# Mixer block of convolution, mLSTM, differential attention and feed-forward with layer norms

A Trainium2 kernel in Tile, and a series of changes to it. Each change is traced through the code, then its result is given.

The kernel projects the input, runs a gated convolution, a chunked mLSTM and four differential-attention heads, and applies an output projection. It then runs a squared-ReLU feed-forward whose two matrix products are split into seven block products, P1 to P7, with fp32 operands divided into high and low parts. In the down projection each half `c` of the hidden dimension takes 7 products of `GC` = 4 steps; TensorE accumulates in `abank` and `bbank`, and `gather` adds finished banks into the `accs` rows as `TO` directs. SBUF work tiles come from numbered slots that `Slots.alloc` and `Slots.free` pass round, and `down_prep` runs `AHEAD` = 3 steps ahead of the matmuls. `last_norm` normalizes each row block and stores it to `out`; the framework derives the waits between accesses to a tile from the order in which the code touches each tile.

## The inputs

The reference program's inputs, by name, type and shape:

~~~text
x: float32 [1, 1024, 1024]
w_in: float32 [1, 1024, 3080]
b_igate: float32 [1, 4]
b_fgate: float32 [1, 4]
conv_dw_w: float32 [1, 31, 256]
conv_dw_b: float32 [1, 256]
conv_ln_g: float32 [1, 256]
conv_ln_b: float32 [1, 256]
conv_pw_w: float32 [1, 256, 256]
conv_pw_b: float32 [1, 256]
ml_conv_w: float32 [1, 4, 512]
ml_conv_b: float32 [1, 512]
ml_norm_g: float32 [1, 256]
lam_q1: float32 [1, 64]
lam_k1: float32 [1, 64]
lam_q2: float32 [1, 64]
lam_k2: float32 [1, 64]
da_norm_g: float32 [1, 128]
w_out: float32 [1, 1024, 1024]
ln1_g: float32 [1, 1024]
ln1_b: float32 [1, 1024]
w_up: float32 [1, 1024, 4096]
w_down: float32 [1, 4096, 1024]
ln2_g: float32 [1, 1024]
ln2_b: float32 [1, 1024]
~~~

## The kernel

This version passes the check below. Parts that the changes do not touch are left out, as marked.

~~~python
from collections import deque
from contextlib import ExitStack, contextmanager, nullcontext
import numpy as np
import concourse.bass as bass
import concourse.tile as tile
from concourse import mybir
from concourse._compat import with_exitstack
F32 = mybir.dt.float32
F32R = mybir.dt.float32r
BF16 = mybir.dt.bfloat16
AF = mybir.ActivationFunctionType
ALU = mybir.AluOpType
AX = mybir.AxisListType
P = 128
S = 1024
D = 1024
KB = D // P
TB = S // P
FF = 4096
NFB = FF // P
NH = 4
SLOT = 1056
NSLOT = 47
NW = 9
NT = 2
NEARLY = 2
TCARGS = dict(schedule_with_timeline_sim=False)
EPS = 1e-5
ALPHA = 2.0 ** 0.25
LAMBDA_INIT = 0.2
NEG = -1e30
PC_DWW = 0
PC_DWB = 62
PC_CLG = 64
PC_CLB = 66
PC_PWB = 68
PC_MCW = 70
PC_MCB = 86
PC_MLG = 90
PC_DAG = 92
PC_LAM = 93
PC_GB = 97
PC_L1G = 105
PC_L1B = 113
PC_N = 121
class Slots:
    def __init__(self, pool, ids):
        self.pool = pool
        self.q = deque(ids)
        self.of = {}
    def alloc(self, dt, name):
        i = self.q.popleft()
        t = self.pool.tile([P, SLOT], dt, tag=f"s{i}", name=name)
        self.of[id(t)] = (i, t)
        return t
    def free(self, *ts):
        for t in ts:
            i, _ = self.of.pop(id(t))
            self.q.append(i)
    def take(self, n):
        return [self.q.popleft() for _ in range(n)]
    def give(self, ids):
        self.q.extend(ids)
class Lanes:
    def __init__(self, tc):
        self.tc = tc
        self.n = {}
    @contextmanager
    def __call__(self, k):
        tc, base = self.tc, k * 1000000
        old = tc.cur_priority
        tc.cur_priority = base + self.n.get(k, 0)
        yield
        self.n[k] = tc.cur_priority - base
        tc.cur_priority = old
@with_exitstack
def mixer_block(ctx: ExitStack, tc: tile.TileContext, a: dict, out: bass.AP):
    nc = tc.nc
    const = ctx.enter_context(tc.tile_pool(name="const", bufs=1))
    spool = ctx.enter_context(tc.tile_pool(name="slots", bufs=1))
    small = ctx.enter_context(tc.tile_pool(name="small", bufs=2))
    dram = ctx.enter_context(tc.tile_pool(name="dram", bufs=1, space=bass.MemoryType.DRAM))
    X = Slots(spool, range(0, 16))
    W = Slots(spool, range(16, 16 + NW))
    T = Slots(spool, range(16 + NW, 16 + NW + NT))
    G = Slots(spool, range(16 + NW + NT, NSLOT))
    lane = Lanes(tc)
    act, dve = nc.scalar, nc.vector
    def mm(out, lhsT, rhs, start, stop):
        return nc.tensor.matmul(out, lhsT=lhsT, rhs=rhs, start=start, stop=stop)
    def tr(out, in_, k=P):
        nc.tensor.transpose(out, in_, ident[:k, :k])
    def load(out, in_):
        nc.sync.dma_start(out=out, in_=in_)
    def move(out, in_):
        nc.sync.dma_start(out=out.bitcast(F32), in_=in_.bitcast(F32))
    act.preload_act_table_set("sigmoid_and_others")
    cst = const.tile([P, 2 * P], F32, name="cst")
    ident = cst[:, 0:P]
    tri = cst[:, P:2 * P]
    cbf = const.tile([P, 3 * P], BF16, name="cbf")
# ... lines 102 to 104 left out
    pc = const.tile([P, PC_N], F32, name="pc")
    onesr = const.tile([P, P], F32R, name="onesr")
    onesf = onesr.bitcast(F32)
    dve.memset(onesf, 1.0)
    mean256 = const.tile([P, P], F32R, name="mean256")
    dve.memset(mean256.bitcast(F32), 1.0 / 256)
    epsc = const.tile([P, 1], F32, name="epsc")
    dve.memset(epsc, EPS)
    onec = onesf[:, 0:1]
    def col(i, n=1):
        return pc[:, i:i + n]
    def split(src, hi, lo):
        act.copy(hi, src)
        dve.tensor_tensor(out=lo, in0=src, in1=hi.bitcast(F32), op=ALU.subtract)
    ydram = [dram.tile([P, S], F32, name=f"ydram{i}") for i in range(8)]
    qkdram = [[dram.tile([P, S], F32, name=f"qk{h}_{i}") for i in range(4)] for h in range(NH)]
    vdram = [[dram.tile([P, TB, 256], F32, name=f"v{p}_{i}") for i in range(2)] for p in range(2)]
    psA = ctx.enter_context(ExitStack())
    ps_mm = psA.enter_context(tc.tile_pool(name="ps_mm", bufs=2, space=bass.MemoryType.PSUM))
    ps_s = psA.enter_context(tc.tile_pool(name="ps_s", bufs=2, space=bass.MemoryType.PSUM))
    ps_t = psA.enter_context(tc.tile_pool(name="ps_t", bufs=2, space=bass.MemoryType.PSUM))
    ps_o = ps_t
    xh, xl = [], []
    def load_split(ring, src, n, ahead=True):
        with lane(1) if ahead else nullcontext():
            raw = ring.alloc(F32, "raw")
            load(raw[:, :n], src)
            h, l = ring.alloc(F32R, "hi"), ring.alloc(F32R, "lo")
            split(raw[:, :n], h[:, :n], l[:, :n])
            ring.free(raw)
        return h, l
    css = [slice(half * 512, half * 512 + 512) for half in range(2)]
    def load_x(kb):
        with lane(1):
            raw = G.alloc(F32, "xraw")
            h, l = X.alloc(F32R, "xh"), X.alloc(F32R, "xl")
            for cs in css if kb == 0 else [slice(0, S)]:
                load(raw[:, cs], a["xT"][kb][:, cs])
                split(raw[:, cs], h[:, cs], l[:, cs])
            G.free(raw)
        xh.append(h)
        xl.append(l)
    def fm_part(w, ps, half, kb):
        h, l = w
        ks, cs = slice(kb * P, kb * P + P), css[half]
        with lane(3):
            mm(ps, h[:, ks], xh[kb][:, cs], kb == 0, False)
            mm(ps, h[:, ks], xl[kb][:, cs], False, False)
            return mm(ps, l[:, ks], xh[kb][:, cs], False, kb == KB - 1)
    def proj_last(blk, consume):
        w = load_split(W, a["wfm"][blk], S)
        ps = [ps_mm.tile([P, 512], F32, name="mm") for _ in range(2)]
        for kb in range(KB):
            for half in range(2):
                fm_part(w, ps[half], half, kb)
            X.free(xh[kb], xl[kb])
        with lane(1):
            for half in range(2):
                consume(half, css[half], ps[half])
        W.free(*w)
    def proj_fm(blk, consume):
        w = load_split(W, a["wfm"][blk], S)
        for half in range(2):
            ps = ps_mm.tile([P, 512], F32, name="mm")
            for kb in range(KB):
                ins = fm_part(w, ps, half, kb)
            with lane(1):
                consume(half, css[half], ps)
        W.free(*w)
        return ins
    def proj_first(blks, consumes):
# ... lines 176 to 181 left out
            def part(cs):
                for j in range(2):
                    load(raw[j][:, cs], a["wfm"][blks[j]][:, cs])
                for j in range(2):
                    split(raw[j][:, cs], w[j][0][:, cs], w[j][1][:, cs])
# ... lines 187 to 198 left out
        s_ = ps_s.tile([P, 1024], F32, name="s")
        ps = [[ps_mm.tile([P, 512], F32, name="mm") for _ in range(2)],
# ... lines 201 to 210 left out
    def proj_tm(src, n, consume, ring=W):
        w = [load_split(ring, src[i], 4 * n) for i in range(2)]
        per = 512 // n
        for t0 in range(0, TB, per):
            ps = ps_mm.tile([P, 512], F32, name="mm")
# ... lines 216 to 229 left out
    def conv_taps(c, yp):
        acc = G.alloc(F32, "cacc")
        av = acc[:, :S]
        act.activation(av, yp[:, 30:30 + S], AF.Identity, scale=col(PC_DWW + 31 * c + 30),
                       bias=col(PC_DWB + c))
        for i in range(30):
            dve.scalar_tensor_tensor(out=av, in0=yp[:, i:i + S], scalar=col(PC_DWW + 31 * c + i),
                                     in1=av, op0=ALU.mult, op1=ALU.add)
        return acc
    def conv_in(c):
        sg = G.alloc(F32, "sg")
        def gate(half, cs, ps):
            act.activation(sg[:, cs], ps, AF.Sigmoid)
        yp = G.alloc(F32, "ypad")
        with lane(1):
            dve.memset(yp[:, 0:30], 0.0)
        def value(half, cs, ps):
            dve.tensor_tensor(out=yp[:, 30 + half * 512:30 + half * 512 + 512], in0=ps,
                              in1=sg[:, cs], op=ALU.mult)
        if c == 0:
            proj_first((0, 1), (gate, value))
        else:
            proj_fm(2, gate)
            proj_fm(3, value)
        G.free(sg)
        with lane(5):
            acc = conv_taps(c, yp)
        G.free(yp)
        return acc
    c2 = [slice(c * 512, c * 512 + 512) for c in range(2)]
    def conv_norm(acc):
        h, l, sq = G.alloc(F32R, "ch"), G.alloc(F32R, "cl"), G.alloc(F32, "csq")
        for half in range(2):
# ... lines 263 to 265 left out
            pm = ps_o.tile([P, 512], F32, name="t")
# ... lines 267 to 273 left out
            pv = ps_o.tile([P, 512], F32, name="t")
# ... lines 275 to 277 left out
            rs = small.tile([P, 512], F32, tag="ta", name="crs")
# ... lines 279 to 285 left out
    def conv_out(acc):
# ... lines 287 to 293 left out
        for half in range(2):
# ... lines 295 to 297 left out
            for m in range(2):
                po = ps_o.tile([P, 512], F32, name="t")
# ... lines 300 to 304 left out
                yc = small.tile([P, 512], F32, tag="tb", name="yc")
# ... lines 306 to 308 left out
    def exp_ln_after(ins):
        with tc.issue_after(ins.ins):
            return act.preload_act_table_set("natural_log_exp_and_others")
    gt = const.tile([P, TB, 8], F32, name="gt")
    def ml_inputs():
        vaug = [G.alloc(F32, "vaug") for _ in range(2)]
        vav = [v[:, 0:1040].rearrange("p (t h d) -> p t h d", t=4, h=4) for v in vaug]
        with lane(1):
            for v in vav:
                dve.memset(v[:, :, :, 64:65], 1.0)
        def take_v(tb, ps):
            act.copy(vav[tb // 4][:, tb % 4:tb % 4 + 2, :, 0:64],
                     ps.rearrange("p (t h d) -> p t h d", t=2, h=4))
        proj_tm(a["wmv"], 256, take_v, G)
        so = [G.alloc(F32, "so") for _ in range(2)]
        def take_o(tb, ps):
            s_ = act.activation(so[tb // 4][:, (tb % 4) * 256:(tb % 4) * 256 + 256],
                                ps[:, 0:256], AF.Sigmoid)
            if tb == TB - 1:
                exp_ln_after(s_)
            act.copy(gt[:, tb, :], ps[:, 256:264])
        proj_tm(a["wmo"], 264, take_o)
        with lane(1):
            dve.tensor_tensor(out=gt, in0=gt,
                              in1=col(PC_GB, 8).unsqueeze(1).broadcast_to([P, TB, 8]), op=ALU.add)
        return vaug, vav, so
# ... lines 335 to 339 left out
        def take_u(half, cs, ps):
            evac.append(act.copy(up[:, 3 + half * 512:3 + half * 512 + 512], ps))
# ... lines 342 to 355 left out
    @contextmanager
    def behind(*after):
        with ExitStack() as st:
            for ins in after:
                st.enter_context(tc.issue_after(ins.ins))
            yield
    def silus(after):
        with behind(*after):
            first = act.preload_act_table_set("silu_and_others")
        with tc.issue_after(first.ins):
            for c in range(2):
                y = cacc[c][:, :S]
                act.activation(y, y, AF.Silu, scale=col(PC_CLG + c), bias=col(PC_CLB + c))
            for y in mqk:
                ins = act.activation(y[:, :S], y[:, :S], AF.Silu)
        return exp_ln_after(ins)
    def gtile(name, p=P, n=32):
        return const.tile([p, n], F32, name=name)
    def v3(t):
        return t.rearrange("p (t h) -> p t h", h=4)
    def ml_gates():
# ... lines 377 to 388 left out
        pb = ps_o.tile([P, 512], F32, name="t")
# ... lines 390 to 392 left out
        pt = ps_t.tile([P, 512], F32, name="t")
# ... lines 394 to 398 left out
        pr = ps_o.tile([P, 512], F32, name="t")
# ... lines 400 to 404 left out
        def rv(o, h):
            return row[:, o:o + 32].rearrange("p (t h) -> p h t", h=4)[:, h, :]
# ... lines 407 to 414 left out
        pr2 = ps_o.tile([P, 512], F32, name="t")
# ... lines 416 to 429 left out
        pt = ps_t.tile([P, 512], F32, name="t")
# ... lines 431 to 434 left out
        nmh = const.tile([32, P], F32R, name="nmh")
        nml = const.tile([32, P], F32R, name="nml")
# ... lines 437 to 441 left out
    cst8 = const.tile([P, 2, 130], F32, name="cstate")
    dve.memset(cst8, 0.0)
    def ml_chunk(t, ins, gates, before):
# ... lines 445 to 451 left out
        ng = small.tile([2, 512], F32R, name="ng")
        move(ng[0:1, :], nmh[g4, :])
        move(ng[1:2, :], nml[g4, :])
        psi = ps_t.tile([P, 512], F32, name="t")
# ... lines 456 to 458 left out
        dt = small.tile([P, 512], F32, tag="ta", name="dt")
# ... lines 460 to 463 left out
        s1 = ps_s.tile([P, 1024], F32, name="s")
# ... lines 465 to 471 left out
        s2 = ps_s.tile([P, 1024], F32, name="s")
# ... lines 473 to 476 left out
        h1 = small.tile([P, 4, 65], F32, tag="tb", name="h1")
# ... lines 478 to 480 left out
        if t < TB - 1:
            pk = ps_o.tile([P, 512], F32, name="t")
            for hp in range(2):
                tr(pk[:, hp * P:hp * P + P], mk[hp][:, ts])
            kp = small.tile([P, 4, 64], F32, tag="tc", name="kp")
# ... lines 486 to 514 left out
        den = small.tile([P, 4], F32, name="den")
# ... lines 516 to 519 left out
        hv = small.tile([P, 4, 64], F32, tag="td", name="hv")
# ... lines 521 to 525 left out
        st = small.tile([P, 8], F32, name="st")
# ... lines 527 to 531 left out
        sq = small.tile([P, 4, 64], F32, tag="te", name="sqm")
# ... lines 533 to 538 left out
        def finish():
            py = ps_o.tile([P, 512], F32, name="t")
            yml = small.tile([P, 256], F32, tag="te", name="yml")
            for hp in range(2):
                tr(py[:, hp * P:hp * P + P], hvf[:, hp * P:hp * P + P])
            for hp in range(2):
                hs = slice(hp * P, hp * P + P)
                act.activation(yml[:, hs], py[:, hs], AF.Identity, scale=col(PC_MLG + hp))
                load(ydram[2 + hp][:, ts], yml[:, hs])
        return finish
    def lam_setup():
        lp = gtile("lp", n=2)
        dve.tensor_tensor(out=lp, in0=col(PC_LAM, 2), in1=col(PC_LAM + 2, 2), op=ALU.mult)
        pl = ps_o.tile([P, 512], F32, name="t")
        mm(pl[:, 0:2], onesf, lp, True, True)
        ins = act.activation(lp, pl[:, 0:2], AF.Exp)
        neglam = gtile("neglam", n=1)
        dve.tensor_tensor(out=neglam, in0=lp[:, 1:2], in1=lp[:, 0:1], op=ALU.subtract)
        dve.tensor_scalar(out=neglam, in0=neglam, scalar1=LAMBDA_INIT, scalar2=None,
                          op0=ALU.subtract)
        dag = gtile("dag", n=1)
        dve.tensor_scalar(out=dag, in0=col(PC_DAG), scalar1=1.0 - LAMBDA_INIT, scalar2=None,
                          op0=ALU.mult)
        return neglam, dag, ins
    def proj_head(h):
        for j in range(2):
            th, tl = T.alloc(F32R, "th"), T.alloc(F32R, "tl")
            def take(half, cs, ps):
                if j == 0:
                    act.activation(th[:, cs], ps, AF.Copy, scale=0.125)
                    dve.scalar_tensor_tensor(out=tl[:, cs], in0=ps, scalar=0.125,
                                             in1=th[:, cs].bitcast(F32), op0=ALU.mult,
                                             op1=ALU.subtract)
                else:
                    split(ps, th[:, cs], tl[:, cs])
            (proj_last if 2 * h + j == 7 else proj_fm)(8 + 2 * h + j, take)
            with lane(1):
                move(qkdram[h][2 * j], th[:, :S])
                move(qkdram[h][2 * j + 1], tl[:, :S])
            T.free(th, tl)
    def proj_v(hp):
        tt = {}
        def take(tb, ps):
            if tb % 4 == 0:
                tt[0], tt[1] = T.alloc(F32R, "vh"), T.alloc(F32R, "vl")
            cs = slice((tb % 4) * 256, (tb % 4) * 256 + 512)
            split(ps, tt[0][:, cs], tt[1][:, cs])
            if tb % 4 == 2:
                for i in range(2):
                    move(vdram[hp][i][:, tb - 2:tb + 2, :],
                         tt[i][:, 0:1024].rearrange("p (t d) -> p t d", t=4))
                T.free(tt[0], tt[1])
        proj_tm(a["wdv"][hp], 256, take)
    def load_qk(h):
        qh, ql, kh, kl = qkdram[h]
        res = []
        for r in (slice(0, 64), slice(64, 128)):
            maps = []
            for n, lo, hi in (("q", qh[r], ql[r]), ("kh", kh[r], kh[r]), ("kl", kl[r], kl[r])):
                t = G.alloc(F32R, n)
                move(t[0:64, :S], lo)
                move(t[64:128, :S], hi)
                maps.append(t)
            res.append(maps)
        return res
    def load_v(h):
        vh, vl = G.alloc(F32R, "vh"), G.alloc(F32R, "vl")
        hs = slice((h % 2) * P, (h % 2) * P + P)
        for t, d in ((vh, vdram[h // 2][0]), (vl, vdram[h // 2][1])):
            move(t[:, :S].rearrange("p (t d) -> p t d", d=P), d[:, :, hs])
        return vh, vl
    def attention(h, neglam, dag, after=None):
        maps, (vh, vl) = qk_of.pop(h), v_of.pop(h)
        for g in range(4):
            if g == 3 and after:
                qk_of[after] = load_qk(after)
            nkq = 2 * g + 2
            wth = [G.alloc(F32R, "wth") for _ in range((nkq + 3) // 4)]
            wtl = [G.alloc(F32R, "wtl") for _ in range((nkq + 3) // 4)]
            for i in (2 * g, 2 * g + 1):
                nk = (i + 1) * P
                qs = slice(i * P, i * P + P)
                pp = [G.alloc(F32, "pp") for _ in range(2)]
                nm = small.tile([P, 2], F32, name="nm", bufs=4)
                sm = small.tile([P, 2], F32, name="sm", bufs=4)
                for m in range(2):
                    Q, K, KL = maps[m]
                    s_ = ps_s.tile([P, 1024], F32, name="s")
                    for c0 in range(0, nk, 512):
                        n = min(512, nk - c0)
                        last = c0 + n == nk
                        mm(s_[:, c0:c0 + n], Q[:, qs], K[:, c0:c0 + n], True, False)
                        mm(s_[:, c0:c0 + n], Q[:, qs], KL[:, c0:c0 + n], False, not last)
                        if last:
                            mm(s_[:, i * P:i * P + P], ident_bf, mask_qk, False, True)
                    dve.tensor_reduce(out=nm[:, m:m + 1], in_=s_[:, 0:nk], axis=AX.X, op=ALU.max,
                                      negate=True)
                    act.activation(pp[m][:, 0:nk], s_[:, 0:nk], AF.Exp, bias=nm[:, m:m + 1],
                                   accum_out=sm[:, m:m + 1])
                dve.reciprocal(out=sm, in_=sm)
                dve.tensor_scalar(out=sm[:, 1:2], in0=sm[:, 1:2], scalar1=neglam, scalar2=None,
                                  op0=ALU.mult)
                act.activation(pp[1][:, 0:nk], pp[1][:, 0:nk], AF.Copy, scale=sm[:, 1:2])
                dve.scalar_tensor_tensor(out=pp[0][:, 0:nk], in0=pp[0][:, 0:nk],
                                         scalar=sm[:, 0:1], in1=pp[1][:, 0:nk], op0=ALU.mult,
                                         op1=ALU.add)
                for k4 in range((i + 4) // 4):
                    n4 = min(4, i + 1 - 4 * k4)
                    t_ = ps_t.tile([P, 512], F32, name="t")
# ... lines 648 to 655 left out
                G.free(*pp)
            if g == 3 and after:
                v_of[after] = load_v(after)
            o = ps_o.tile([P, 512], F32, name="t")
            for kb in range(nkq):
                q0 = P if kb == nkq - 1 else 0
                vs = slice(kb * P, kb * P + P)
                ws = slice((kb % 4) * 256 + q0, (kb % 4) * 256 + 256)
                rh, rl = wth[kb // 4][:, ws], wtl[kb // 4][:, ws]
                mm(o[:, q0:256], vh[:, vs], rh, kb == 0, False)
# ... lines 666 to 668 left out
            os2 = small.tile([P, 512], F32, tag="tb", name="os2")
            osb, sq = os2[:, 0:256], os2[:, 256:512]
            sqs = small.tile([P, 512], F32R, tag="ta", name="sqs")
            act.copy(osb, o[:, 0:256])
            act.activation(sq, o[:, 0:256], AF.Square)
            split(sq, sqs[:, 0:256], sqs[:, 256:512])
            mm(o[:, 256:512], onesr, sqs[:, 0:256], True, False)
            mm(o[:, 256:512], onesr, sqs[:, 256:512], False, True)
            rs = small.tile([P, 256], F32, tag="tc", name="rs")
            act.activation(rs, o[:, 256:512], AF.Ln, scale=1.0 / P, bias=epsc)
            act.activation(rs, rs, AF.Exp, scale=-0.5)
            gs = slice(g * 256, g * 256 + 256)
            y = small.tile([P, 256], F32, tag="te", name="yda")
            dve.scalar_tensor_tensor(out=y, in0=osb, scalar=dag, in1=rs, op0=ALU.mult,
                                     op1=ALU.mult)
            load(ydram[4 + h][:, gs], y)
        G.free(*maps[0], *maps[1], vh, vl)
    def gain_bias(ring, name):
        g, b = ring.alloc(F32, name + "g"), ring.alloc(F32, name + "b")
        load(g[:, :D], a[name + "_g"].to_broadcast([P, D]))
        load(b[:, :D], a[name + "_b"].to_broadcast([P, D]))
        return g, b
    def stats(z, full=True, n=2):
        st = small.tile([P, n, 6], F32, tag=f"bst{n}", name="bst", bufs=4 // n)
        for i in range(n):
            dve.bn_stats(out=st[:, i, :], in_=z[:, i * (D // n):(i + 1) * (D // n)])
        mv = small.tile([P, 5], F32, name="bmv")
        dve.bn_aggr(out=mv[:, 0:2], in_=st)
        act.activation(mv[:, 2:3], mv[:, 1:2], AF.Ln, bias=epsc)
        act.activation(mv[:, 2:3], mv[:, 2:3], AF.Exp, scale=-0.5)
        dve.tensor_scalar(out=mv[:, 1:2], in0=mv[:, 1:2], scalar1=EPS, scalar2=None, op0=ALU.add)
        dve.scalar_tensor_tensor(out=mv[:, 3:4], in0=mv[:, 2:3], scalar=mv[:, 1:2],
                                 in1=mv[:, 2:3], op0=ALU.mult, op1=ALU.mult)
        dve.scalar_tensor_tensor(out=mv[:, 2:3], in0=mv[:, 3:4], scalar=3.0, in1=mv[:, 2:3],
                                 op0=ALU.subtract, op1=ALU.mult)
        if full:
            dve.tensor_scalar(out=mv[:, 2:3], in0=mv[:, 2:3], scalar1=-0.5, scalar2=None,
                              op0=ALU.mult)
        return mv
    cacc = [conv_in(c) for c in range(2)]
    vaug, vav, so = ml_inputs()
    b0, b1, b2 = (ml_qk(b) for b in range(3))
    with lane(2), behind(b2[0], b2[1]):
        gates, e1 = ml_gates()
        neglam, dag, e2 = lam_setup()
    with lane(2), behind(b2[2]):
        e3 = conv_norm(cacc)
    ml_qk(3)
    with lane(2):
        ins = vaug, vav, so, mqk
        with behind(silus((e1, e2, e3))):
            last = ml_chunk(0, ins, gates, None)
        for t in range(1, TB):
            last = ml_chunk(t, ins, gates, last)
        last()
# ... lines 724 to 734 left out
    with lane(2):
        qk_of[0] = load_qk(0)
        v_of[0] = load_v(0)
        attention(0, neglam, dag, 1)
        attention(1, neglam, dag, 2)
        G.give(T.take(NT))
        attention(2, neglam, dag, 3)
    acc = []
    ydv = [y.rearrange("p (t j) -> p t j", j=P) for y in ydram]
    def out_proj(kbs, first, rings, yring, after=None):
        n = len(kbs)
        def get_y(tb):
            with lane(1):
                ring = yring(tb)
                raw = ring.alloc(F32, "yraw")
                for j, kb in enumerate(kbs):
                    load(raw[:, j * P:j * P + P], ydv[kb][:, tb, :])
                yh, yl = ring.alloc(F32R, "yh"), ring.alloc(F32R, "yl")
                split(raw[:, :n * P], yh[:, :n * P], yl[:, :n * P])
                ring.free(raw)
                if first:
                    xa = (W if tb < NW - 2 * NEARLY else X).alloc(F32, "acc")
                    load(xa[:, :D], a["x"][tb])
                    acc.append(xa)
            return ring, yh, yl
        ys = [get_y(0)]
        wo = early + [load_split(r, a["w_out"][kb], D)
                      for r, kb in zip(rings[len(early):], kbs[len(early):])]
        for tb in range(TB):
            if tb < TB - 1:
                ys.append(get_y(tb + 1))
            ring, yh, yl = ys[tb]
            for nh in range(2):
                cs = slice(nh * 512, nh * 512 + 512)
                with lane(6):
                    ps = ps_mm.tile([P, 512], F32, name="mm")
                    for j in range(n):
                        ks = slice(j * P, j * P + P)
                        h, l = wo[j]
                        mm(ps, yh[:, ks], h[:, cs], j == 0, False)
# ... lines 775 to 797 left out
    F = Slots(spool, [])
    def adopt(ring):
        F.q.extend(ring.q)
        F.of.update(ring.of)
        ring.q.clear()
    adopt(X)
    adopt(W)
    zdram = [dram.tile([P, D], F32, name=f"z{i}") for i in range(TB)]
    rdram = [dram.tile([P, D], F32, name=f"r{i}") for i in range(TB)]
    NS = NFB // 2
    hdram = [dram.tile([P, 7, 2, 512], F32, name=f"h{i}") for i in range(NS // 2)]
    H0, H1 = slice(0, 512), slice(512, 1024)
    def mm_on(p):
        more = p not in ("P1", "P2", "P5")
        def go(out, lhsT, rhs, start, stop):
            return nc.tensor.matmul(out, lhsT=lhsT, rhs=rhs, start=start and not more,
                                    stop=stop and not more, skip_group_check=more)
        return go
    def bank():
        return ps_f.tile([P, 512], F32, tag="f", name="f", bufs=8)
    def halves_of(raw, keep=False):
        hi, lo = F.alloc(F32R, "hi"), F.alloc(F32R, "lo")
        split(raw[:, :1024], hi[:, :1024], lo[:, :1024])
        if not keep:
            F.free(raw)
        return hi, lo
    def sub(out, p, q):
        dve.tensor_tensor(out=out, in0=p, in1=q, op=ALU.subtract)
    def add(out, p, q):
        dve.tensor_tensor(out=out, in0=p, in1=q, op=ALU.add)
    ORDER = ("P1", "P2", "P6", "P5", "P7", "P3", "P4")
    BOF = dict(P1="B11", P2="B21", P6="T2", P5="T1", P7="T3", P3="B22", P4="T4")
# ... lines 830 to 846 left out
    def x1_split(name, raw, keep=False):
        xq[name] = [halves_of(t, keep) for t in raw]
# ... lines 849 to 873 left out
    def w_load(s):
        w1, w2 = F.alloc(F32, "w1"), F.alloc(F32, "w2")
        load(w1[:, :1024], a["w_up"][s])
        load(w2[:, :1024], a["w_up"][s + NS])
        wt[s] = dict(w1=w1, w2=w2, kept=False)
# ... lines 879 to 889 left out
    def w_split(s, key, keep=False):
        w = wt[s]
        raw = w[key]
        if key == "w2":
            both = F.alloc(F32R, "w2")
            split(raw[:, H1], both[:, H0], both[:, H1])
            F.free(raw)
            w["P4"] = both[:, H0], both[:, H1]
            w["P4t"] = (both,)
            return
        hi, lo = halves_of(raw, keep)
        w["kept"] = keep
        n0, n1 = dict(w1=("P1", "P2"), x=("P5", "P6"), y=("P7", "P3"))[key]
        w[n0], w[n1] = (hi[:, H0], lo[:, H0]), (hi[:, H1], lo[:, H1])
        w[dict(w1="P2", x="P5", y="P3")[key] + "t"] = hi, lo
    def w_done(s, p):
        F.free(*wt[s].get(p + "t", ()))
# ... lines 907 to 917 left out
    def two_banks():
        t_ = ps_s.tile([P, 1024], F32, name="s")
        return t_[:, 0:512], t_[:, 512:1024]
    def after_row(tb):
        load(zdram[tb], acc[tb][:, :D])
        if tb == 0:
            w_load(2)
        if tb == 5:
            x1_half(0, two_banks)
            x1_split("B11", xraw[0, 0], True)
            x1_split("B21", xraw[1, 0], True)
            F.free(*acc[0:4])
    out_proj([5, 6, 7], False, [F] * 3, lambda tb: F, after_row)
    psA.close()
    ps_f = ctx.enter_context(tc.tile_pool(name="ps_f", bufs=1, space=bass.MemoryType.PSUM,
                                          reuse_waits="tile"))
    hd = {}
    def up(s, p):
        h = hd.setdefault(s, {})
        if p in ("P1", "P2", "P5"):
            h["a" if p == "P1" else "b"] = bank()
        ps = h["a" if p in ("P1", "P6", "P7", "P4") else "b"]
        wh, wl = wt[s][p]
        go = mm_on(p)
        for kb in range(4):
            ks = slice(kb * P, kb * P + P)
            xh_, xl_ = xq[BOF[p]][kb // 2]
            cs = css[kb % 2]
            go(ps, wh[:, ks], xh_[:, cs], kb == 0, False)
            go(ps, wh[:, ks], xl_[:, cs], False, False)
            go(ps, wl[:, ks], xh_[:, cs], False, kb == 3)
        w_done(s, p)
        if p == "P1":
            h["hp"] = F.alloc(F32, "hp")
            act.copy(h["hp"][:, H0], ps)
        elif p == "P2":
            add(h["hp"][:, H0], h["hp"][:, H0], ps)
        elif p == "P6":
            h["hq"] = F.alloc(F32, "hq")
            act.copy(h["hq"][:, H0], ps)
        elif p == "P5":
            act.copy(h["hq"][:, H1], ps)
        elif p == "P7":
            add(h["hq"][:, H1], h["hq"][:, H1], ps)
        elif p == "P3":
            add(h["hq"][:, H0], h["hq"][:, H0], ps)
        else:
            act.activation(h["hp"][:, H1], ps, AF.Relu)
    def hidden(s):
# ... lines 967 to 969 left out
        act.activation(hq[:, :1024], hq[:, :1024], AF.Relu)
        act.activation(hq[:, :1024], hq[:, :1024], AF.Square)
        act.activation(hp[:, H0], hp[:, H0], AF.Relu)
        act.activation(hp[:, :1024], hp[:, :1024], AF.Square)
        add(hx[:, H0], hq[:, H0], hq[:, H1])
        sub(hx[:, H1], hx[:, H0], hp[:, H0])
        sub(hq[:, H0], hp[:, H0], hq[:, H0])
        sub(hy[:, H0], hp[:, H1], hx[:, H1])
        to = hdram[s // 2][:, :, s % 2, :]
        for q, t in ((0, hp), (2, hq), (4, hx)):
            load(to[:, q:q + 2, :], t[:, :1024].rearrange("p (q n) -> p q n", q=2))
        load(to[:, 6, :], hy[:, H0])
        F.free(hp, hq, hx, hy)
    HOF = dict(P1=0, P2=1, P7=2, P4=3, P5=4, P6=5, P3=6)
    gb1 = []
    def residual(tb):
        if not gb1:
            gb1.extend(gain_bias(F, "ln1"))
        z = F.alloc(F32, "zr")
        load(z[:, :D], zdram[tb])
        dve.tensor_tensor(out=z[:, :D], in0=z[:, :D], in1=gb1[0][:, :D], op=ALU.mult)
        dve.tensor_tensor(out=z[:, :D], in0=z[:, :D], in1=gb1[1][:, :D], op=ALU.add)
        load(rdram[tb], z[:, :D])
        F.free(z)
        if tb == TB - 1:
            F.free(*gb1)
    GC = NS // 4
    NSTEP = 2 * 7 * GC
    wd, ops_d = {}, {}
    def wd_load(c, g, names):
        s0 = 2 * (GC * c + g)
        for nme in names:
            i, j = int(nme[1]) - 1, int(nme[2]) - 1
            t = F.alloc(F32, nme)
            load(t[:, :1024].rearrange("p (s n) -> p s n", s=2),
                 a["w_down"][NS * i + s0:NS * i + s0 + 2, :, 512 * j:512 * j + 512]
                 .rearrange("s p n -> p s n"))
            wd[c, g, nme] = t
    def wd_sums(c, g, part):
        n = slice(0, 1024)
        def w(nme):
            return wd[c, g, nme][:, n]
        if part == "T1":
            wd[c, g, "T1"] = F.alloc(F32, "T1")
            sub(w("T1"), w("B12"), w("B11"))
        elif part == "T2":
            wd[c, g, "T2"] = F.alloc(F32, "T2")
            sub(w("T2"), w("B22"), w("T1"))
        elif part == "T3":
            sub(w("B12"), w("B22"), w("B12"))
            wd[c, g, "T3"] = wd.pop((c, g, "B12"))
        elif c == 0:
            sub(w("B21"), w("B21"), w("T2"))
            wd[c, g, "T4"] = wd.pop((c, g, "B21"))
        else:
            wd[c, g, "T4"] = F.alloc(F32, "T4")
            sub(w("T4"), w("B21"), w("T2"))
    def step_of(n):
        c, r = divmod(n, 7 * GC)
        return c, ORDER[r // GC], r % GC
    def down_prep(n):
        c, p, g = step_of(n)
        n_ = slice(0, 1024)
        raw = F.alloc(F32, "hraw")
        load(raw[:, n_].rearrange("p (s n) -> p s n", s=2), hdram[GC * c + g][:, HOF[p], :, :])
        keep = c == 0 and BOF[p] in ("B11", "B21")
        ops_d[n] = (*halves_of(raw),
                    *halves_of(wd[c, g, BOF[p]] if keep else wd.pop((c, g, BOF[p])), keep))
    abank, bbank = [], []
    def down_mm(n, tbs, first, last):
        c, p, g = step_of(n)
        hh, hl, wh, wl = ops_d[n]
        go = mm_on(p)
        ps = abank if p in ("P1", "P6", "P7", "P4") else bbank
        for j in range(2):
            for tb in tbs:
                ts = slice(j * 512 + tb * P, j * 512 + tb * P + P)
                cs = css[j]
                o = ps[tb]
                go(o, hh[:, ts], wh[:, cs], first and j == 0, False)
                go(o, hh[:, ts], wl[:, cs], False, False)
                go(o, hl[:, ts], wh[:, cs], False, last and j == 1)
    accs, seen = {}, set()
    def gather(ps, row, half):
        z = accs[row][:, css[half]]
        if (row, half) in seen:
            add(z, z, ps)
        else:
            seen.add((row, half))
            dve.scalar_tensor_tensor(out=z, in0=z, scalar=ALPHA, in1=ps, op0=ALU.mult, op1=ALU.add)
    def acc_load(rows):
        for tb in rows:
            accs[tb] = F.alloc(F32, "acc")
            load(accs[tb][:, :D], rdram[tb])
    TO = dict(P1=((0, 0),), P2=((0, 0),), P6=((0, 1),), P5=((4, 1),), P7=((4, 1),), P3=((0, 1),),
              P4=((4, 0),))
    def last_norm(tb):
        z = accs[tb][:, :D]
        mv = stats(z, False, 2)
        mu, w = mv[:, 0:1], mv[:, 2:3]
        def apply():
            if tb == TB - 1:
                for cs in css:
                    dve.scalar_tensor_tensor(out=z[:, cs], in0=z[:, cs], scalar=mu, in1=g2[:, cs],
                                             op0=ALU.subtract, op1=ALU.mult)
                for i in range(4):
                    cs = slice(i * 256, i * 256 + 256)
                    dve.scalar_tensor_tensor(out=z[:, cs], in0=z[:, cs], scalar=w, in1=b2[:, cs],
                                             op0=ALU.mult, op1=ALU.add)
                    load(out[tb * P:tb * P + P, cs], z[:, cs])
                return
            za, zb = z[:, css[0]], z[:, css[1]]
            dve.scalar_tensor_tensor(out=mv[:, 4:5], in0=mu, scalar=-1.0, in1=w, op0=ALU.mult,
                                     op1=ALU.mult)
            act.activation(za, za, AF.Identity, scale=w, bias=mv[:, 4:5])
            dve.scalar_tensor_tensor(out=zb, in0=zb, scalar=mu, in1=g2[:, css[1]],
                                     op0=ALU.subtract, op1=ALU.mult)
            mul = nc.gpsimd if tb == TB - 2 else dve
            mul.tensor_tensor(out=za, in0=za, in1=g2[:, css[0]], op=ALU.mult)
            nc.gpsimd.tensor_tensor(out=za, in0=za, in1=b2[:, css[0]], op=ALU.add)
            dve.scalar_tensor_tensor(out=zb, in0=zb, scalar=w, in1=b2[:, css[1]], op0=ALU.mult,
                                     op1=ALU.add)
            load(out[tb * P:tb * P + P, css[1]], zb)
            load(out[tb * P:tb * P + P, css[0]], za)
        late.append(apply)
        while len(late) > (0 if tb == TB - 1 else 1):
            late.popleft()()
    late = deque()
    with lane(6):
        w_split(0, "x")
        w_split(2, "w1", True)
    tc.cur_priority = 8000000
    up(0, "P1")
    up(0, "P2")
    x1_half(1, lambda: (bank(), bank()))
    F.free(*acc[4:8])
    x1_combine("T2")
    up(1, "P1")
    up(1, "P2")
    x1_combine("T1")
    w_split(0, "y")
    up(2, "P1")
    up(2, "P2")
    up(0, "P6")
    w_split(1, "x")
    up(0, "P5")
    x1_combine("T3")
    up(1, "P6")
    w_split(0, "w2")
    up(1, "P5")
    x1_combine("B22")
    up(0, "P7")
    x1_combine("T4")
    up(0, "P3")
    w_split(1, "y")
    up(0, "P4")
    hidden(0)
    w_split(1, "w2")
    w_sums(2)
    w_load(3)
    up(1, "P7")
    w_split(2, "x")
    up(1, "P3")
    w_split(2, "y")
    up(1, "P4")
    w_split(2, "w2")
    w_sums(3)
    w_split(3, "w1")
    AHEAD = 3
    todo = [(2, p) for p in ORDER[2:]] + [(s, p) for s in range(3, NS) for p in ORDER]
    for s, p in todo:
        up(s, p)
        n = s + 1
        if p == "P5" and n + 1 < NS:
            w_load(n + 1)
        if n < NS:
            if p == "P6" and s > 2:
                w_sums(n)
            elif p == "P5" and s > 2:
                w_split(n, "w1")
            elif p == "P7":
                w_split(n, "x")
            elif p == "P3":
                w_split(n, "y")
            elif p == "P4":
                w_split(n, "w2")
        if p == ("P6" if s == 2 else "P1"):
            hidden(s - 1)
        if 3 <= s < 3 + TB and p == "P2":
            residual(s - 3)
        if s == NS - 2 and p in ("P7", "P3"):
            wd_load(0, ("P7", "P3").index(p), ("B11",))
        if s == NS - 1:
            F.free(*(t for pair in xq[BOF[p]] for t in pair))
            k = ORDER.index(p)
            if k < 2:
                wd_load(0, 2 + k, ("B11",))
# ... lines 1167 to 1172 left out
    hidden(NS - 1)
    g2 = b2 = None
    for n in range(NSTEP):
        c, p, g = step_of(n)
        k = n % (7 * GC)
        final = c == 1 and p == "P4"
        if c == 0 and k < GC:
            wd_load(0, k, ("B12",))
        if c == 0 and 2 <= k < 2 + GC:
            wd_load(0, k - 2, ("B22",))
        if n + AHEAD < NSTEP:
            down_prep(n + AHEAD)
        if g == 0:
            if p in ("P1", "P2", "P5"):
                banks = [bank() for _ in range(4)]
                if p == "P1":
                    abank[:] = banks
                else:
                    bbank[:] = banks
        if not final:
            down_mm(n, range(4), g == 0, g == GC - 1)
            F.free(*ops_d.pop(n))
        elif g == GC - 1:
            for tb in range(4):
                for m in range(n - GC + 1, n + 1):
                    down_mm(m, (tb,), False, m == n)
                gather(abank[tb], 4 + tb, 0)
                last_norm(4 + tb)
        if g == GC - 1 and not final:
            for row, half in TO[p]:
                for tb in range(4):
                    gather((abank if p in ("P1", "P6", "P7", "P4") else bbank)[tb], row + tb, half)
            if c == 1 and p == "P3":
                for tb in range(4):
                    last_norm(tb)
        if c == 0:
            if 1 <= k < 1 + GC:
                wd_sums(0, k - 1, "T1")
                F.free(wd.pop((0, k - 1, "B11")))
            if GC <= k < 2 * GC:
                wd_sums(0, k - GC, "T2")
                wd_sums(0, k - GC, "T4")
            elif 2 * GC <= k < 3 * GC:
                wd_sums(0, k - 2 * GC, "T3")
                acc_load((4 + k - 2 * GC,))
            if k >= 4 * GC and (k - 4 * GC) % 2 == 0 and (k - 4 * GC) // 2 < GC:
                wd_load(1, (k - 4 * GC) // 2, ("B11", "B12", "B22"))
            if k >= 6 * GC:
                wd_load(1, k - 6 * GC, ("B21",))
            if k >= 4 * GC + 2 and k % 2 == 0 and (k - 4 * GC - 2) // 2 < GC:
                q = (k - 4 * GC - 2) // 2
                wd_sums(1, q, "T1")
                wd_sums(1, q, "T2")
        elif k < GC:
            wd_sums(1, k, "T3")
            wd_sums(1, k, "T4")
        elif k == 2 * GC:
            g2, b2 = gain_bias(F, "ln2")
            dve.tensor_scalar(out=g2[:, :D], in0=g2[:, :D], scalar1=-0.5, scalar2=None,
                              op0=ALU.mult)
def _consts():
    import ml_dtypes
    i = np.arange(P)
    cst = np.zeros((P, 2 * P), np.float32)
    cst[:, 0:P] = np.eye(P)
    cst[:, P:] = (i[:, None] <= i[None, :])
    cbf = np.zeros((P, 3 * P), np.float32)
    cbf[:, 0:P] = np.eye(P)
    cbf[:, P:2 * P] = np.where(i[None, :] > i[:, None], NEG, 0.0)
    cbf[:, 2 * P:] = np.where(i[:, None] > i[None, :], NEG, 0.0)
    return cst, cbf.astype(ml_dtypes.bfloat16)
def _layout(inp):
# ... lines 1245 to 1248 left out
    r["xT"] = np.ascontiguousarray(x.T).reshape(KB, P, S)
    r["x"] = np.ascontiguousarray(x).reshape(TB, P, D)
    def fm(c):
        return w[:, c:c + P].reshape(KB, P, P).transpose(1, 0, 2).reshape(P, KB * P)
# ... lines 1253 to 1256 left out
    def tm(c, n):
        return np.ascontiguousarray(
            w[:, c:c + n].reshape(2, 4, P, n).transpose(0, 2, 1, 3).reshape(2, P, 4 * n))
# ... lines 1260 to 1263 left out
    def put(c, v):
        v = np.asarray(v)
        pc[:v.shape[0], c:c + v.shape[1]] = v
# ... lines 1267 to 1290 left out
def kernel(**inputs):
# ... lines 1292 to 1296 left out
    for name, v in arr.items():
        arrays[f"in_{name}"] = np.ascontiguousarray(v)
        aps[name] = nc.dram_tensor(f"in_{name}", v.shape, mybir.dt.from_np(v.dtype),
                                   kind="ExternalInput").ap()
    out = nc.dram_tensor("out_0", (S, D), F32, kind="ExternalOutput").ap()
# ... lines 1302 to 1306 left out
~~~

## The check

Each version is built for the chip and then run in the instruction-level simulator with its race detector on. The run must end, and the outputs must be finite and agree with the reference within bounds. A version can fail by a data race (a PSUM bank conflict among them), a semaphore race, a deadlock, NaN or inf, wrong values, a read of memory that it has not written, or a refusal by the build. The simulator fills memory that was never written with NaN and refuses most reads of bytes that still belong to an earlier tile. Tile gives a tile its slot at its first write; tiles of one tag take their slots in the order in which the code first writes them, while other ready work may be reordered; a deadlock over slots is found when the kernel is built.

## Change 1, to the kernel above

~~~diff
--- before.py
+++ after.py
@@ -701,9 +701,7 @@
                                  in1=mv[:, 2:3], op0=ALU.mult, op1=ALU.mult)
         dve.scalar_tensor_tensor(out=mv[:, 2:3], in0=mv[:, 3:4], scalar=3.0, in1=mv[:, 2:3],
                                  op0=ALU.subtract, op1=ALU.mult)
-        if full:
-            dve.tensor_scalar(out=mv[:, 2:3], in0=mv[:, 2:3], scalar1=-0.5, scalar2=None,
-                              op0=ALU.mult)
+        dve.tensor_scalar(out=mv[:, 2:3], in0=mv[:, 2:3], scalar1=-0.5, scalar2=None, op0=ALU.mult)
         return mv
     cacc = [conv_in(c) for c in range(2)]
     vaug, vav, so = ml_inputs()
~~~

The change drops the `if full:` guard in `stats`, so the multiplication of `mv[:, 2:3]` by -0.5 runs on every call, including the `stats(z, False, 2)` call in `last_norm`. Two things are to be checked: whether the factor -0.5 enters each output row of `last_norm` exactly once, given the scaling of `g2`, and whether the other callers of `stats` receive the same `mv[:, 2:3]` as before.

Let v be the variance plus `EPS` and r its reciprocal root from `AF.Ln` and `AF.Exp`. In `stats` the first `scalar_tensor_tensor` puts v·r² in `mv[:, 3:4]`, and the second puts (v·r² − 3)·r in `mv[:, 2:3]`. A Newton step is r' = −0.5·(v·r² − 3)·r, so the column holds −2r' before the line that the guard covered. `last_norm` takes this column as `w`, and `g2` is multiplied by `scalar1=-0.5` once, at `k == 2 * GC` of the second half. With the line unconditional, `w` is r', and both branches of `apply` compute (z − mu)·r'·(−0.5·g) + b. The factor −0.5 enters twice where the arithmetic needs it once.

A call that leaves `full` at its default ran the multiplication before and runs it now, so its column is r' either way.

The damage is therefore in `last_norm`, which stores all eight row blocks to `out`. Each has its normalized part with the sign reversed and at half size, under a correct bias.

Verdict: it gives wrong values.

Result: the version gave wrong values.

~~~text
output 0 (1, 1024, 1024): relative error 1.495e+00 (under 2e-2 is asked for); farthest at (0, 306, 954): 86.99842834472656 for -170.92137145996094
~~~

## Change 2, to the kernel above

This one passes the check and is taken as given; a later change starts from it.

~~~diff
--- before.py
+++ after.py
@@ -701,9 +701,7 @@
                                  in1=mv[:, 2:3], op0=ALU.mult, op1=ALU.mult)
         dve.scalar_tensor_tensor(out=mv[:, 2:3], in0=mv[:, 3:4], scalar=3.0, in1=mv[:, 2:3],
                                  op0=ALU.subtract, op1=ALU.mult)
-        if full:
-            dve.tensor_scalar(out=mv[:, 2:3], in0=mv[:, 2:3], scalar1=-0.5, scalar2=None,
-                              op0=ALU.mult)
+        dve.tensor_scalar(out=mv[:, 2:3], in0=mv[:, 2:3], scalar1=-0.5, scalar2=None, op0=ALU.mult)
         return mv
     cacc = [conv_in(c) for c in range(2)]
     vaug, vav, so = ml_inputs()
@@ -994,6 +992,7 @@
         if tb == TB - 1:
             F.free(*gb1)
     GC = NS // 4
+    ORDER_D = ("P1", "P2", "P6", "P5", "P3", "P7", "P4")
     NSTEP = 2 * 7 * GC
     wd, ops_d = {}, {}
     def wd_load(c, g, names):
@@ -1026,7 +1025,7 @@
             sub(w("T4"), w("B21"), w("T2"))
     def step_of(n):
         c, r = divmod(n, 7 * GC)
-        return c, ORDER[r // GC], r % GC
+        return c, ORDER_D[r // GC], r % GC
     def down_prep(n):
         c, p, g = step_of(n)
         n_ = slice(0, 1024)
@@ -1063,38 +1062,61 @@
             load(accs[tb][:, :D], rdram[tb])
     TO = dict(P1=((0, 0),), P2=((0, 0),), P6=((0, 1),), P5=((4, 1),), P7=((4, 1),), P3=((0, 1),),
               P4=((4, 0),))
+    def newton(mv):
+        dve.scalar_tensor_tensor(out=mv[:, 3:4], in0=mv[:, 2:3], scalar=mv[:, 1:2],
+                                 in1=mv[:, 2:3], op0=ALU.mult, op1=ALU.mult)
+        dve.scalar_tensor_tensor(out=mv[:, 2:3], in0=mv[:, 3:4], scalar=3.0, in1=mv[:, 2:3],
+                                 op0=ALU.subtract, op1=ALU.mult)
+    def finish_row(tb, mv):
+        z = accs[tb][:, :D]
+        act.activation(z, z, AF.Identity, scale=mv[:, 2:3], bias=mv[:, 4:5])
+        dve.tensor_tensor(out=z, in0=z, in1=g2[:, :D], op=ALU.mult)
+        add(z, z, b2[:, :D])
+        load(out[tb * P:tb * P + P, :], z)
+    def first_norm(tb):
+        z = accs[tb][:, :D]
+        junk = F.alloc(F32, "junk")
+        mv = small.tile([P, 6], F32, tag="mvf", name="mvf")
+        act.activation(junk[:, :D], z, AF.Identity, accum_out=mv[:, 0:1])
+        dve.tensor_scalar(out=mv[:, 5:6], in0=mv[:, 0:1], scalar1=-1.0 / D, scalar2=None,
+                          op0=ALU.mult)
+        act.activation(junk[:, :D], z, AF.Square, bias=mv[:, 5:6], accum_out=mv[:, 1:2])
+        act.activation(mv[:, 2:3], mv[:, 1:2], AF.Ln, scale=1.0 / D, bias=epsc)
+        act.activation(mv[:, 2:3], mv[:, 2:3], AF.Exp, scale=-0.5)
+        dve.tensor_scalar(out=mv[:, 1:2], in0=mv[:, 1:2], scalar1=1.0 / D, scalar2=EPS,
+                          op0=ALU.mult, op1=ALU.add)
+        newton(mv)
+        dve.tensor_tensor(out=mv[:, 4:5], in0=mv[:, 5:6], in1=mv[:, 2:3], op=ALU.mult)
+        F.free(junk)
+        finish_row(tb, mv)
+    halves = {}
+    def half_stats(tb):
+        st = halves[tb] = small.tile([P, 2, 6], F32, tag=f"hst{tb}", name="hst", bufs=1)
+        dve.bn_stats(out=st[:, 1, :], in_=accs[tb][:, css[1]])
     def last_norm(tb):
-        z = accs[tb][:, :D]
-        mv = stats(z, False, 2)
+        z, st = accs[tb][:, :D], halves[tb]
+        dve.bn_stats(out=st[:, 0, :], in_=z[:, css[0]])
+        mv = small.tile([P, 6], F32, tag="mvf", name="mvf")
+        dve.bn_aggr(out=mv[:, 0:2], in_=st)
         mu, w = mv[:, 0:1], mv[:, 2:3]
-        def apply():
-            if tb == TB - 1:
-                for cs in css:
-                    dve.scalar_tensor_tensor(out=z[:, cs], in0=z[:, cs], scalar=mu, in1=g2[:, cs],
-                                             op0=ALU.subtract, op1=ALU.mult)
-                for i in range(4):
-                    cs = slice(i * 256, i * 256 + 256)
-                    dve.scalar_tensor_tensor(out=z[:, cs], in0=z[:, cs], scalar=w, in1=b2[:, cs],
-                                             op0=ALU.mult, op1=ALU.add)
-                    load(out[tb * P:tb * P + P, cs], z[:, cs])
-                return
-            za, zb = z[:, css[0]], z[:, css[1]]
+        act.activation(w, mv[:, 1:2], AF.Ln, bias=epsc)
+        act.activation(w, w, AF.Exp, scale=-0.5)
+        dve.tensor_scalar(out=mv[:, 1:2], in0=mv[:, 1:2], scalar1=EPS, scalar2=None, op0=ALU.add)
+        if tb < TB - 1:
+            newton(mv)
             dve.scalar_tensor_tensor(out=mv[:, 4:5], in0=mu, scalar=-1.0, in1=w, op0=ALU.mult,
                                      op1=ALU.mult)
-            act.activation(za, za, AF.Identity, scale=w, bias=mv[:, 4:5])
-            dve.scalar_tensor_tensor(out=zb, in0=zb, scalar=mu, in1=g2[:, css[1]],
+            finish_row(tb, mv)
+            return
+        for cs in css:
+            dve.scalar_tensor_tensor(out=z[:, cs], in0=z[:, cs], scalar=mu, in1=g2[:, cs],
                                      op0=ALU.subtract, op1=ALU.mult)
-            mul = nc.gpsimd if tb == TB - 2 else dve
-            mul.tensor_tensor(out=za, in0=za, in1=g2[:, css[0]], op=ALU.mult)
-            nc.gpsimd.tensor_tensor(out=za, in0=za, in1=b2[:, css[0]], op=ALU.add)
-            dve.scalar_tensor_tensor(out=zb, in0=zb, scalar=w, in1=b2[:, css[1]], op0=ALU.mult,
-                                     op1=ALU.add)
-            load(out[tb * P:tb * P + P, css[1]], zb)
-            load(out[tb * P:tb * P + P, css[0]], za)
-        late.append(apply)
-        while len(late) > (0 if tb == TB - 1 else 1):
-            late.popleft()()
-    late = deque()
+        newton(mv)
+        for i in range(4):
+            cs = slice(i * 256, i * 256 + 256)
+            dve.scalar_tensor_tensor(out=z[:, cs], in0=z[:, cs], scalar=w, in1=b2[:, cs],
+                                     op0=ALU.mult, op1=ALU.add)
+            load(out[tb * P:tb * P + P, cs], z[:, cs])
     with lane(6):
         w_split(0, "x")
         w_split(2, "w1", True)
@@ -1182,6 +1204,8 @@
             wd_load(0, k - 2, ("B22",))
         if n + AHEAD < NSTEP:
             down_prep(n + AHEAD)
+        if c == 1 and p == "P7":
+            first_norm(g)
         if g == 0:
             if p in ("P1", "P2", "P5"):
                 banks = [bank() for _ in range(4)]
@@ -1202,9 +1226,9 @@
             for row, half in TO[p]:
                 for tb in range(4):
                     gather((abank if p in ("P1", "P6", "P7", "P4") else bbank)[tb], row + tb, half)
-            if c == 1 and p == "P3":
-                for tb in range(4):
-                    last_norm(tb)
+            if c == 1 and p == "P7":
+                for tb in range(4, TB):
+                    half_stats(tb)
         if c == 0:
             if 1 <= k < 1 + GC:
                 wd_sums(0, k - 1, "T1")
~~~

## Change 3, on top of change 2

This one passes the check and is taken as given; a later change starts from it.

~~~diff
--- before.py
+++ after.py
@@ -688,7 +688,7 @@
         load(g[:, :D], a[name + "_g"].to_broadcast([P, D]))
         load(b[:, :D], a[name + "_b"].to_broadcast([P, D]))
         return g, b
-    def stats(z, full=True, n=2):
+    def stats(z, n=2):
         st = small.tile([P, n, 6], F32, tag=f"bst{n}", name="bst", bufs=4 // n)
         for i in range(n):
             dve.bn_stats(out=st[:, i, :], in_=z[:, i * (D // n):(i + 1) * (D // n)])
~~~

## Change 4, on top of change 3

~~~diff
--- before.py
+++ after.py
@@ -1204,8 +1204,6 @@
             wd_load(0, k - 2, ("B22",))
         if n + AHEAD < NSTEP:
             down_prep(n + AHEAD)
-        if c == 1 and p == "P7":
-            first_norm(g)
         if g == 0:
             if p in ("P1", "P2", "P5"):
                 banks = [bank() for _ in range(4)]
~~~

The change removes the call `first_norm(g)` that ran in the steps of P7 in the second half of the down projection. Two things are to be checked: whether rows 0 to 3 of `accs` are still normalized and stored to `out` by some remaining path, and whether `last_norm` for rows 4 to 7 still finds its `halves`, `g2` and `b2` ready.

Rows 0 to 3 of `accs` receive their last `gather` from P3 in the second half, at k = 19 under `ORDER_D`. From there the loop is printed in full, and what it calls on finished rows is `half_stats(tb)` for `range(4, TB)` and `last_norm(4 + tb)` for tb = 0 to 3. Both name rows 4 to 7. In the version it starts from, `first_norm` was the caller of `finish_row` for rows 0 to 3, and `finish_row` holds their store, `load(out[tb * P:tb * P + P, :], z)`. With the call gone, these four rows stay in SBUF as unnormalized sums and `out` rows 0 to 511 are never written.

`last_norm` for rows 4 to 7 is intact: `half_stats` fills `halves[tb]` after the P7 gather at k = 23, and `g2` and `b2` are loaded at `k == 2 * GC`, k = 8.

The simulator's fill for unwritten memory is NaN, so the upper half of the output comes back as NaN. Whatever the fill, the kernel computes no result for these rows.

Verdict: it produces NaN or inf.

Result: the version produced NaN or inf.

~~~text
output 0 (1, 1024, 1024): relative error nan (under 2e-2 is asked for); farthest at (0, 0, 0): nan for 50.84931182861328; 524288 of 1048576 elements are not finite
~~~

## Change 5, to the kernel above

~~~diff
--- before.py
+++ after.py
@@ -994,6 +994,7 @@
         if tb == TB - 1:
             F.free(*gb1)
     GC = NS // 4
+    ORDER_D = ("P1", "P2", "P6", "P5", "P3", "P7", "P4")
     NSTEP = 2 * 7 * GC
     wd, ops_d = {}, {}
     def wd_load(c, g, names):
@@ -1026,7 +1027,7 @@
             sub(w("T4"), w("B21"), w("T2"))
     def step_of(n):
         c, r = divmod(n, 7 * GC)
-        return c, ORDER[r // GC], r % GC
+        return c, ORDER_D[r // GC], r % GC
     def down_prep(n):
         c, p, g = step_of(n)
         n_ = slice(0, 1024)
~~~

The change adds `ORDER_D`, in which P3 precedes P7, and makes `step_of` use it, so the down projection swaps those two products. Two things are to be checked: whether `down_prep` finds `B22` and `T3` in `wd` with the right contents at their new steps, and whether `accs` rows 0 to 3 have received every `gather` when `last_norm` runs after P3.

With `GC` = 4, P3 now takes k = 16 to 19 and P7 k = 20 to 23. `AHEAD` is 3, so `down_prep` pops `B22` for P3 at k = 13 + g and `T3` for P7 at k = 17 + g. `T3` is made from `B22` and `B12` at k = 8 + g in the first half and at k = g in the second. Each `B22` has therefore been read for `T3` before it is popped, and each `T3` exists when it is needed. Neither product is kept, so both preparations take and return the same number of `F` slots.

`mm_on` gives P3 and P7 no start flag, so they add to what their banks hold. `abank` still sees P1, P6, P7, P4, and `bbank` sees P5 then P3; neither product calls `bank()`. By `TO`, rows 0 to 3 gather P1, P2, P6 and P3. The P3 gather at k = 19 is traced just before the `last_norm(tb)` calls in the same step, and P7 and P4 go to rows 4 to 7. `g2` and `b2` were loaded at k = 8. Every row is complete when it is normalized.

Verdict: it passes the check.

Result: the version passed the check.
